# A change to a kernel

A Trainium2 kernel in raw Bass. Each change is traced through the code before it is run; then its result is given, and at the end why.

## The inputs

From the reference program:

~~~python
D_MODEL = 1024
BATCH = 1
SEQ = 256
DEPTH = 2
N_META = 16
DN_HEADS = 4
DN_DK = 128
DN_DV = 128
DN_KEY = DN_HEADS * DN_DK
DN_VAL = DN_HEADS * DN_DV
CONV_W = 4
CHUNK = 64
SA_HEADS = 8
SA_DH = 64
SA_W = SA_HEADS * SA_DH
IDX_HEADS = 8
IDX_DH = 64
K_MAX = 256
Q_BLOCK = 128
ROPE_THETA = 10000.0
MIX_W = DN_VAL + SA_W
N_GROUPS = 4
EXP_PER_GROUP = 8
N_EXPERTS = N_GROUPS * EXP_PER_GROUP
TOP_K_IN_GROUP = 2
D_EXPERT = 256
DEEPNORM_ALPHA = (2.0 * DEPTH) ** 0.25
DEEPNORM_BETA = (8.0 * DEPTH) ** -0.25
SPLIT_SIZES = (DN_KEY, DN_KEY, DN_VAL, DN_VAL, DN_HEADS, DN_HEADS,
               SA_W, SA_W, SA_W, IDX_HEADS * IDX_DH, IDX_DH, IDX_HEADS)
SPLIT_POINTS = tuple(int(s) for s in np.cumsum(SPLIT_SIZES)[:-1])
D_IN_PROJ = int(sum(SPLIT_SIZES))
VALUE_COLS = (2, 8)
F32 = jnp.float32
MEM_LEN = 256
NSA_HEADS = 8
NSA_GROUPS = 2
NSA_HEAD_DIM = 64
CMP_BLOCK = 32
CMP_STRIDE = 16
CMP_HIDDEN = 4 * NSA_HEAD_DIM
SEL_BLOCK = 64
N_SEL = 16
WINDOW = 512
GLA_HEADS = 4
def setup_inputs(seed=0):
    out = dict(first_inputs(seed))
    for name, value in second_inputs(seed + 1).items():
        if name != "x":
            out[name + "_2"] = value
    return out
def setup_inputs(seed=0):
    import zlib
    import numpy as np
    out = dict(_drawn_inputs(seed))
    spreads = {}
    factors = {'dn_norm_g': 5.228,
     'b_grp': 5.007,
     'b_rtr': 4.242,
     'ln_mix_2': 5.64,
     'b_merge_2': 8.0,
     'nsa_q_norm_2': 8.0,
     'nsa_k_norm_2': 8.0,
     'cmp_pe_2': 29.596,
     'gla_b_gate_2': 8.0,
     'gla_norm_2': 8.0,
     'mem_norm_2': 8.0,
     'mem_q_norm_2': 8.0,
     'mem_k_norm_2': 8.0,
     'ln_mlp_2': 3.414}
    for name, (base, spread) in spreads.items():
        noise = np.random.default_rng([zlib.crc32(name.encode()), seed]).standard_normal(out[name].shape)
        drawn = base * np.exp(spread * noise) if base else spread * noise
        out[name] = jnp.asarray(drawn.astype(out[name].dtype))
    for name, factor in factors.items():
        out[name] = (out[name] * factor).astype(out[name].dtype)
    return out
~~~

## The kernel

This version passes the check below. Parts that the changes do not touch are left out, as marked.

~~~python
from contextlib import ExitStack
import numpy as np
import concourse.bass as bass
from concourse import mybir
F32 = mybir.dt.float32
I32 = mybir.dt.int32
ALU = mybir.AluOpType
ACT = mybir.ActivationFunctionType
AX = mybir.AxisListType
P = 128
D = 1024
KT = D // P
DEPTH = 2
N_META = 16
SEQ = 256
T = SEQ + N_META
TILES = [(0, 16), (16, 128), (144, 128)]
TOP_K = SEQ // 4
# ... lines 19 to 25 left out
BIG = 1e30
# ... lines 27 to 36 left out
    def add(self, name, slot, dmas=1):
        before = self.last_in_slot[slot]
# ... lines 39 to 46 left out
        before = self.chunks[name][2]
        return None if before is None else (self.used, before)
def constants():
    i = np.arange(P)
    c = {}
    c["ident"] = np.eye(P)
# ... lines 53 to 60 left out
    c["causal"] = np.stack([(t[None, :] <= (t0 + i)[:, None]) for t0, _ in TILES], 1)
# ... lines 62 to 86 left out
    w_in = A["w_in"].rearrange("l (k p) n -> l p k n", p=P)
    for c in range(AHEAD):
        w = m.W[:, c, :].rearrange("p (k n) -> p k n", k=KT)
        nc.sync.dma_start(w, w_in[l, :, :, 512 * c:512 * c + 512]).then_inc(m.ahead, 16)
def projection_time(n):
    if n < 12:
# ... lines 93 to 103 stand in the diff
    W, ring, ps = m.W, m.ring, m.ps
    plan = [("conv", f"in{c}", 128 * j, 4 * c + j) for c in range(3) for j in range(4)]
    plan += [("bai", "in8", 0, j) for j in range(3)]
    plan += [("rope", "in8", 16, 0)]
    plan += [("rope", "in7", 128 * j, 1 + j) for j in range(4)]
    plan += [("rope", "in4", 128 * j, 5 + j) for j in range(4)]
    plan += [("rope", "in5", 128 * j, 9 + j) for j in range(4)]
    plan += [("sv", "in6", 0, j) for j in range(3)]
    plan += [("z", "in3", 128 * j, j) for j in range(4)]
    taker = {"conv": "act", "z": "act", "rope": "act", "sv": "act", "bai": "dve"}
    rope_dst = [m.ikT[:, :]] + [x[:, j, :] for x in (m.iqT, m.sqT, m.skT) for j in range(4)]
    turned = [(m.ikT[:, :].unsqueeze(1), 1), (m.iqT[:, :, :], 5), (m.sqT[:, :, :], 9), (m.skT[:, :, :], 13)]
    def taken(n):
        who = taker[plan[n][0]]
        return (S["proj_by_act"] if who == "act" else S["proj_by_dve"]), sum(taker[p[0]] == who for p in plan[:n + 1])
    def on_sync(sp):
        pr = m.prm
# ... lines 121 to 126 left out
        for r0, n, ap in src:
            sp.dma_start(pr[r0:r0 + n, :], ap).then_inc(S["params_loaded"], 16)
        bc = m.rows
        sp.dma_start(bc[:, 0:4], A["a_log"].rearrange("l (a n) -> l a n", a=1)[l].to_broadcast([P, 4])).then_inc(S["rows_loaded"], 16)
        sp.dma_start(bc[:, 4:8], A["dt_bias"].rearrange("l (a n) -> l a n", a=1)[l].to_broadcast([P, 4])).then_inc(S["rows_loaded"], 16)
        sp.dma_start(bc[:, 8:12], A["b_grp"].rearrange("l (a n) -> l a n", a=1)[l].to_broadcast([P, 4])).then_inc(S["rows_loaded"], 16)
        sp.dma_start(bc[:, 12:44], A["b_rtr"].rearrange("l (a n) -> l a n", a=1)[l].to_broadcast([P, 32])).then_inc(S["rows_loaded"], 16)
# ... lines 134 to 169 left out
        swap(1)
        load("in6")
        swap(2)
        load("in3")
        swap(3)
# ... lines 175 to 185 stand in the diff
            if chunk == "in0":
                pe.wait_ge(m.ahead, l * (16 * AHEAD) + 16 * AHEAD)
            elif chunk != last_chunk and int(chunk[2:]) >= AHEAD:
                pe.wait_ge(*ring.arrived(chunk))
            last_chunk = chunk
# ... lines 191 to 193 left out
            for k in range(KT):
                st = dict(start=(k == 0), stop=(k == KT - 1))
                if kind == "sv":
                    t0, nt = TILES[idx]
                    mm = nc.tensor.matmul(bank[0:nt, 0:512], m.hT[:, k, t0:t0 + nt], w[:, k, :], **st)
                elif kind == "bai":
                    t0, nt = TILES[idx]
# ... lines 201 to 206 left out
    def on_scalar(act):
# ... lines 208 to 211 left out
        for n, (kind, chunk, c0, idx) in enumerate(plan):
            if kind != "bai":
                yield projection_time(n) + 3.9
                act.wait_ge(S["proj"], n + 1)
                src = ps[n % 2]
                if kind == "conv":
                    if idx >= 3:
                        act.wait_ge(S["conv"], idx - 2)
                    nc.scalar.activation(m.xpad[:, idx % 3, 3:3 + T], src[:, 0:T], ACT.Copy).then_inc(S["proj_by_act"], 1)
                    convs.append(idx)
                elif kind == "z":
                    nc.scalar.activation(m.zT[:, idx, :], src[:, 0:T], ACT.Copy).then_inc(S["proj_by_act"], 1)
                elif kind == "rope":
                    nc.scalar.activation(rope_dst[idx], src[:, 0:T], ACT.Copy).then_inc(S["proj_by_act"], 1)
                    act.drain().then_inc(S["rope_in"], 1)
                else:
                    nt = TILES[idx][1]
                    nc.scalar.activation(m.sv[0:nt, idx, :], src[0:nt, 0:512], ACT.Copy).then_inc(S["proj_by_act"], 1)
            if len(convs) > 1 or (convs and kind != "conv"):
                yield projection_time(n) + 4.0
                silu(convs.pop(0))
        assert not convs
    def on_vector(dve):
        yield 0
        dve.wait_ge(S["params_turned"], 1)
        nc.vector.tensor_copy(m.prmT[:, 0:81], ps[7][:, 0:81])
        dve.drain().then_inc(S["params_copied"], 1)
        for n, (kind, chunk, c0, idx) in enumerate(plan):
            if kind == "conv":
                yield projection_time(n) + 4.2
                dve.wait_ge(S["proj_by_act"], idx + 1)
# ... lines 243 to 255 left out
            elif kind == "rope" and idx in (0, 4, 8, 12):
                yield projection_time(n) + 7.0
# ... lines 258 to 262 left out
                nc.vector.tensor_tensor(swapped, swapped, m.sin[:, :].unsqueeze(1).to_broadcast([P, w, T]), ALU.mult)
                yield projection_time(n) + 8.0
                nc.vector.tensor_tensor(x, x, m.cos[:, :].unsqueeze(1).to_broadcast([P, w, T]), ALU.mult)
                yield projection_time(n) + 9.0
# ... lines 267 to 269 left out
            elif kind == "bai":
                yield projection_time(n) + 2.0
                dve.wait_ge(S["proj"], n + 1)
                nt = TILES[idx][1]
# ... lines 274 to 278 left out
def delta_rule(nc, m, S, ctx):
    ps = m.ps
    H = 4
    q4, k4, v4 = m.qkvT[:, 0:4, :], m.qkvT[:, 4:8, :], m.qkvT[:, 8:12, :]
    def sb(name, shape):
        return ctx.enter_context(nc.sbuf_tensor(name, shape, F32))
# ... lines 285 to 294 left out
    for s in range(2):
        b = Buffers()
        b.eG, b.kb, b.vb, b.kd, b.dif, b.L, b.A, b.LT, b.LM1, b.X, b.Y = [sb(f"d{s}_{i}", [P, H, P]) for i in range(11)]
# ... lines 298 to 304 left out
    def over_cols(ap, n, w):
        return ap.unsqueeze(2).to_broadcast([n, H, w])
    def over_heads(ap, n, w):
        return ap.unsqueeze(1).to_broadcast([n, H, w])
# ... lines 309 to 314 left out
    def end_time(c, k):
        return level_time(c, steps(TILES[c][1]) + 1) + k
# ... lines 317 to 339 left out
    def chunk_on_tensor(pe, c, t0, n):
# ... lines 341 to 355 left out
        for h in range(H):
            nc.tensor.transpose(lo[0:n, h * P:(h + 1) * P], k4[:, h, t0:t0 + n], m.ident[:, :])
        for h in range(H):
            mm = nc.tensor.transpose(hi[0:n, h * P:(h + 1) * P], v4[:, h, t0:t0 + n], m.ident[:, :])
# ... lines 360 to 369 left out
        for h in range(H):
            nc.tensor.transpose(lo[0:n, h * P:h * P + n], b.L[0:n, h, 0:n], m.ident[0:n, 0:n])
        for h in range(H):
            mm = nc.tensor.transpose(hi[0:n, h * P:h * P + n], b.A[0:n, h, 0:n], m.ident[0:n, 0:n])
        mm.then_inc(S[f"d_LAT{s}"], 1)
        q, qy = earlier(c, 0), earlier(c, 1)
        for v in range(1, steps(n) + 1):
            yield level_time(c, v)
            pe.wait_ge(S[f"d_X{s}"], q + v)
            for h in range(H):
                mm = nc.tensor.matmul(lo[0:n, h * P:h * P + n], b.LM[v % 2][0:n, h, 0:n], b.X[0:n, h, 0:n], start=True, stop=True)
# ... lines 381 to 391 left out
        yield end_time(c, 0)
# ... lines 393 to 398 left out
        yield end_time(c, 3)
# ... lines 400 to 405 left out
        yield end_time(c, 6)
# ... lines 407 to 413 left out
    def on_scalar(act):
# ... lines 415 to 420 left out
        nc.scalar.activation(gt[:, 0, :, :], m.bai[:, :, 0:4], ACT.Exp, scale=-1.0)
        nc.scalar.activation(gt[:, 1, 0, :], m.rows[:, 0:4], ACT.Exp)
        nc.scalar.activation(gt[:, 3, :, :], gt[:, 3, :, :], ACT.Exp, scale=-1.0)
        act.drain()
        nc.scalar.activation(gt[:, 3, :, :], gt[:, 3, :, :], ACT.Ln, bias=1.0).then_inc(S["d_gexp"], 1)
        for j in range(8):
            yield 56.0 + 0.3 * j
            act.wait_ge(S["d_norms"], j + 1)
            nc.scalar.activation(sq[:, j, :], norm_bank(j)[:, 0:T], ACT.Ln, bias=m.eps6[:, 0:1]).then_inc(S["d_ln"], 1)
        yield 59.0
        act.drain()
        nc.scalar.activation(sq[:, :, :], sq[:, :, :], ACT.Exp, scale=-0.5).then_inc(S["d_rnorm"], 1)
        yield from together([chunk_on_scalar(act, c, t0, n) for c, (t0, n) in enumerate(TILES)])
# ... lines 434 to 436 left out
        for h in range(H):
            act.wait_ge(S["d_onorm"], h + 1)
            nc.scalar.activation(sq[:, 4 + h, :], ps[2 + h][:, 0:T], ACT.Ln, bias=m.eps6[:, 0:1], scale=1.0 / P)
        act.drain()
        nc.scalar.activation(sq[:, 4:8, :], sq[:, 4:8, :], ACT.Exp, scale=-0.5).then_inc(S["d_ornorm"], 1)
    def chunk_on_scalar(act, c, t0, n):
# ... lines 443 to 446 left out
        nc.scalar.activation(b.dif[0:n, :, 0:n], b.dif[0:n, :, 0:n], ACT.Exp)
        nc.scalar.activation(b.eG[:, :, 0:n], b4(b.lo, P, n), ACT.Exp)
        nc.scalar.activation(egc[0:n, s, 0, :], gc[0:n, s, :], ACT.Exp)
        nc.scalar.activation(egc[0:n, s, 1, :], egc[0:n, s, 3, :], ACT.Exp)
# ... lines 451 to 453 left out
        nc.scalar.activation(b.AT[0:n, :, 0:n], b4(b.hi, n, n), ACT.Copy)
        q = earlier(c, 0)
        for v in range(1, steps(n) + 1):
            yield level_time(c, v + 0.25)
            act.wait_ge(S[f"d_LX{s}"], q + v)
            nc.scalar.activation(b.Pm[0:n, :, 0:n], b4(b.lo, n, n), ACT.Copy)
            act.drain().then_inc(S[f"d_P{s}"], 1)
        yield end_time(c, 1.5)
        act.wait_ge(S[f"d_wu{s}"], i)
        nc.scalar.activation(b.wT[:, :, 0:n], b4(b.lo, P, n), ACT.Copy)
        nc.scalar.activation(b.u[0:n, :, :], b4(b.hi, n), ACT.Copy)
        act.drain().then_inc(S[f"d_wu_sb{s}"], 1)
        if c == 2:
            yield end_time(c, 4)
            act.drain()
            nc.scalar.activation(m.zT[:, :, :], m.zT[:, :, :], ACT.Silu)
            act.drain().then_inc(S["d_z"], 1)
        yield end_time(c, 8)
        act.wait_ge(S[f"d_oS{s}"], i)
        nc.scalar.activation(oT[:, :, t0:t0 + n], b4(b.lo, P, n), ACT.Copy)
        act.drain().then_inc(S["d_oT"], 1)
    def on_vector(dve):
# ... lines 476 to 478 left out
        nc.vector.tensor_tensor(gt[:, 2, :, :], a, m.rows[:, 4:8].unsqueeze(1).to_broadcast([P, 3, H]), ALU.add)
# ... lines 480 to 491 left out
        nc.vector.reciprocal(beta[:, :, :], gt[:, 0, :, :])
        nc.vector.scalar_tensor_tensor(gate[:, :, :], gt[:, 2, :, :], -1.0,
                                       gt[:, 1, 0:1, :].to_broadcast([P, 3, H]), ALU.mult, ALU.mult)
# ... lines 495 to 500 left out
        yield from together([chunk_on_vector(dve, c, t0, n) for c, (t0, n) in enumerate(TILES)])
# ... lines 502 to 509 left out
        nc.vector.tensor_tensor(m.mixT[:, 0:4, :], oT[:, :, :], m.zT[:, :, :], ALU.mult)
    def chunk_on_vector(dve, c, t0, n):
# ... lines 512 to 521 left out
        nc.vector.tensor_tensor(b.dif[0:n, :, 0:n], over_cols(gc[0:n, s, :], n, n), GB[0:n, :, 0:n], ALU.subtract)
        nc.vector.tensor_tensor(egc[0:n, s, 3, :].unsqueeze(2), GB[0:n, :, n - 1:n], gc[0:n, s, :].unsqueeze(2), ALU.subtract)
# ... lines 524 to 529 left out
        nc.vector.tensor_copy(etot[:, s, :].unsqueeze(2), b.eG[:, :, n - 1:n])
# ... lines 531 to 545 left out
        idn = over_heads(m.ident[0:n, 0:n], n, n)
        nc.vector.tensor_tensor(b.X[0:n, :, 0:n], b.L[0:n, :, 0:n], over_heads(m.level0[0:n, 0:n], n, n), ALU.mult)
        dve.drain()
        nc.vector.tensor_tensor(b.X[0:n, :, 0:n], idn, b.X[0:n, :, 0:n], ALU.subtract)
# ... lines 550 to 556 left out
        nc.vector.tensor_tensor(b.Y[0:n, :, 0:n], idn, b.Y[0:n, :, 0:n], ALU.subtract)
        dve.drain().then_inc(S[f"d_Y{s}"], 1)
        q, qp = earlier(c, 0), earlier(c, -1)
        for v in range(1, steps(n) + 1):
# ... lines 561 to 564 left out
            if v < steps(n):
                dve.wait_ge(S[f"d_YP{s}"], qp + v)
                nc.vector.tensor_tensor(b.X[0:n, :, 0:n], b.X[0:n, :, 0:n], b4(b.lo, n, n), ALU.subtract)
                dve.drain().then_inc(S[f"d_X{s}"], 1)
            dve.wait_ge(S[f"d_PY{s}"], q + v)
            nc.vector.tensor_tensor(b.Y[0:n, :, 0:n], b.Y[0:n, :, 0:n], b4(b.hi, n, n), ALU.subtract)
            dve.drain().then_inc(S[f"d_Y{s}"], 1)
        yield end_time(c, 4.5)
        dve.wait_ge(S[f"d_wu_sb{s}"], i)
        dve.wait_ge(S[f"d_wS{s}"], i)
        nc.vector.tensor_tensor(b.vn[0:n, :, :], b.u[0:n, :, :], b4(b.lo, n), ALU.subtract)
        dve.drain().then_inc(S[f"d_vnew{s}"], 1)
        yield end_time(c, 8)
        dve.wait_ge(S[f"d_oS{s}"], i)
        nc.vector.tensor_tensor(St[:, :, :], St[:, :, :], etot[:, s, :].unsqueeze(2).to_broadcast([P, H, P]), ALU.mult)
        dve.drain()
# ... lines 581 to 589 stand in the diff
    def sb(name, shape):
        return ctx.enter_context(nc.sbuf_tensor(name, shape, F32))
    score = sb("s_score", [P, T])
    work = sb("s_work", [P, T])
    top = sb("s_top", [P, 8])
    keep = sb("s_keep", [P, T])
# ... lines 596 to 609 stand in the diff
            ns = t0 + n
            for h in range(NH):
                q = (c - 1) * NH + h
                yield RANK_START[c] + 1.2 * h
                if q == 0:
                    pe.wait_ge(S["rope_out"], 2)
                    pe.wait_ge(S["d_ln"], 6)
                if q >= 2:
# ... lines 618 to 654 stand in the diff
                    mm = nc.tensor.matmul(ps[7][half(h), h // 2 * P:h // 2 * P + n], m.sv[0:w, j, h * 64:(h + 1) * 64],
                                          pT[0:w, h % 2, j, 0:n], start=(j == 0), stop=(j == c))
                mm.then_inc(S["s_pv"], 1)
    def on_scalar(act):
        for c in (1, 2):
            t0, n = TILES[c]
            ns = t0 + n
            for h in range(NH):
                q = (c - 1) * NH + h
                yield RANK_START[c] + 1.2 * h + 0.6
                act.wait_ge(S["s_idx"], q + 1)
# ... lines 666 to 687 stand in the diff
                yield at + 23.9 + 2.2 * h
# ... lines 689 to 699 stand in the diff
        for c in (1, 2):
            t0, n = TILES[c]
            ns = t0 + n
            at = RANK_START[c]
            caus = m.causal[0:n, c, 0:ns]
            mask = bias[0:n, c - 1, 0:ns]
            for h in range(NH):
                q = (c - 1) * NH + h
                yield at + 1.2 * h + 1.0
                dve.wait_ge(S["s_rel"], q + 1)
                wi = m.bai[0:n, c, 8 + h:9 + h]
                if h == 0:
                    nc.vector.tensor_scalar(score[0:n, 0:ns], rel[0:n, 0, 0:ns], wi, None, ALU.mult)
# ... lines 713 to 726 stand in the diff
                dve.drain()
            yield at + 18.5
            nc.vector.scalar_tensor_tensor(keep[0:n, 0:ns], work[0:n, 0:ns], -2 * BIG, caus, ALU.is_lt, ALU.mult)
# ... lines 730 to 749 stand in the diff
            dve.drain()
            nc.vector.tensor_reduce(mx[0:n, :], lg[0:n, :, 0:ns], AX.X, ALU.max)
# ... lines 752 to 757 stand in the diff
            dve.drain().then_inc(S["s_den"], 1)
    return on_tensor, on_scalar, on_vector
def interleave(*streams):
    for _ in together(streams):
        pass
def together(streams):
    order = [next(s, None) for s in streams]
    while any(o is not None for o in order):
        at, i = min((o, i) for i, o in enumerate(order) if o is not None)
        yield at
# ... lines 768 to 786 left out
def layer_norm_steps(nc, m, signals, g0, b0):
# ... lines 788 to 798 left out
    def on_scalar(act, centred_ready):
# ... lines 800 to 803 left out
        nc.scalar.activation(m.rstd[:, :], m.ps[1][:, 0:T], ACT.Ln, bias=m.eps5[:, 0:1])
        act.drain()
        nc.scalar.activation(m.rstd[:, :], m.rstd[:, :], ACT.Exp, scale=-0.5).then_inc(rstd, 1)
    def on_vector(dve, centred_ready):
        dve.wait_ge(mean, 1)
        for k in range(KT):
            nc.vector.tensor_tensor(centred[:, k, :], m.hT[:, k, :], m.ps[0][:, 0:T], ALU.subtract).then_inc(centred_ready, 1)
# ... lines 811 to 822 left out
def mix_and_route(nc, m, l, A, S):
    W, ring, ps = m.W, m.ring, m.ps
    with ExitStack() as ctx:
        def sb(name, shape):
            return ctx.enter_context(nc.sbuf_tensor(name, shape, F32))
# ... lines 828 to 831 left out
        both = sb("r_both", [P, 3, 32])
# ... lines 833 to 836 left out
        row = sb("r_row", [1, 80])
# ... lines 838 to 840 left out
        with nc.Block() as block:
            @block.sync
            def _(sp):
# ... lines 844 to 853 left out
                for c, slot in ((0, 2), (1, 0)):
                    assert ring.chunks[f"out{c}"][0] == slot
# ... lines 856 to 859 left out
            def _(pe):
                for n in range(KT):
# ... lines 862 to 867 left out
                    for k in range(KT):
                        mm = nc.tensor.matmul(ps[n % 4][:, 0:T], w[:, k, n % 4 * P:n % 4 * P + P], m.mixT[:, k, :], start=(k == 0), stop=(k == KT - 1))
# ... lines 870 to 874 left out
                for c, (t0, n) in enumerate(TILES):
# ... lines 876 to 878 left out
                for c, (t0, n) in enumerate(TILES):
# ... lines 880 to 903 left out
            def _(act):
                on_act(act, S["n1_centred"])
                for c, (t0, n) in enumerate(TILES):
# ... lines 907 to 910 left out
                    for q in ((0, 1, 2, 3), (4, 5), ())[c]:
# ... lines 912 to 914 left out
                        nc.scalar.activation(rows, ps[q % 2][0:nt, :].rearrange("t (p k) -> t p k", k=KT), ACT.Copy).then_inc(S["r_rows_sb"], 1)
            @block.vector
            def _(dve):
# ... lines 918 to 923 left out
                for c, (t0, n) in enumerate(TILES):
                    dve.wait_ge(S["r_logit"], c + 1)
                    lg, col = r[0:n, 0, :], r[0:n, 2, :]
# ... lines 927 to 1010 left out
def experts(nc, m, l, A, S):
    ring, ps = m.ring, m.ps
    NB_ROW = MAX_GROUPS * BLOCKS_GROUP
    G = BLOCKS_GROUP
    with ExitStack() as ctx:
        def sb(name, shape):
            return ctx.enter_context(nc.sbuf_tensor(name, shape, F32))
# ... lines 1018 to 1037 left out
        with nc.Block() as block:
# ... lines 1039 to 1119 left out
            def _(act):
                n = later(act)
                def copy_tokens(g):
                    act.wait_ge(S["e_gather0"], g + 1)
                    nc.scalar.activation(hs[:, 0:4, :], ps[0][:, :].rearrange("p (k s) -> p k s", k=4), ACT.Copy)
# ... lines 1125 to 1129 left out
                def results(g):
                    act.wait_ge(S["e_down"], g + 1)
                    act.wait_ge(S["e_part"], g * KT + KT)
                    for h in range(2):
                        nc.scalar.activation(y[:, 512 * h:512 * h + 512], ps[4 + h][:, :], ACT.Copy)
# ... lines 1135 to 1145 left out
            def _(dve):
                n = later(dve)
                dve.drain().then_inc(S["e_y_free"], 2)
                def select():
                    nc.vector.tensor_tensor(eq[:, :, :, :], m.slot_of[:, :, :].unsqueeze(3).to_broadcast([P, 3, 2, P]),
                                            m.count[:, :].unsqueeze(1).unsqueeze(1).to_broadcast([P, 3, 2, P]), ALU.is_equal)
# ... lines 1152 to 1179 left out
                for c, (t0, nt) in enumerate(TILES):
                    nc.vector.scalar_tensor_tensor(spot[0:nt, c, :], ps[6][0:nt, 32 * c:32 * c + 32], float(SLOTS_BLOCK), m.shift[0:nt, :], ALU.is_le, ALU.mult)
                dve.drain()
                for c, (t0, nt) in enumerate(TILES):
                    nc.vector.tensor_tensor(spot[0:nt, c, :], spot[0:nt, c, :], ps[6][0:nt, 32 * c:32 * c + 32], ALU.add)
                dve.drain()
                for c, (t0, nt) in enumerate(TILES):
                    nc.vector.tensor_tensor(spot[0:nt, c, :], spot[0:nt, c, :], m.slot0[0:nt, :], ALU.add)
                dve.drain()
                for c, (t0, nt) in enumerate(TILES):
                    nc.vector.tensor_tensor(place[0:nt, c, :, :], spot[0:nt, c, :].unsqueeze(1).to_broadcast([nt, 2, 32]), m.pick[0:nt, c, :, :], ALU.mult)
                dve.drain()
                for c, (t0, nt) in enumerate(TILES):
                    nc.vector.tensor_reduce(m.val[0:nt, c, 0:2], place[0:nt, c, :, :], AX.X, ALU.add)
                dve.drain()
                for c, (t0, nt) in enumerate(TILES):
# ... lines 1196 to 1198 left out
                for c, (t0, nt) in enumerate(TILES):
                    nc.vector.tensor_tensor(spread[0:nt, c, :, :], m.ones[0:nt, :].unsqueeze(1).to_broadcast([nt, 4, P]),
                                            m.val[0:nt, c, :].unsqueeze(2).to_broadcast([nt, 4, P]), ALU.mult)
# ... lines 1202 to 1228 left out
                dve.drain()
                nc.vector.tensor_copy(m.hT[:, :, :], m.yT[:, :, :])
                dve.drain().then_inc(S["n2_ready"], 1)
                on_dve(dve, S["n2_centred"])
SEMS1 = """params_loaded params_turned params_copied rows_loaded proj proj_by_act proj_by_dve rope_in rope_swapped rope_out conv conv_silu
# ... lines 1234 to 1239 stand in the diff
e_sel e_gather0 e_gather1 e_hs0 e_hs1 e_up e_sil e_hid e_turn e_hidT e_down e_y e_y_free e_back e_part n2_ready n2_centred n2_mean n2_squares n2_var n2_rstd""".split()
def clear(nc, signals, ring):
    for s in signals + list(ring.loaded) + [ring.used]:
        nc.sync.sem_clear(s)
    nc.all_engine_barrier()
def first_block(nc, ps, xT, A, x, meta):
    with ExitStack() as ctx:
        def sb(name, shape):
            return ctx.enter_context(nc.sbuf_tensor(name, shape, F32))
# ... lines 1249 to 1253 left out
        m.ps, m.xT = ps, xT
        K = load_constants(nc, ctx, C)
        m.ident, m.ones, m.mean_w, m.cum = K["ident"], K["ones"], K["mean_w"], K["cum"]
        m.incl, m.level0, m.levelsT = K["incl"], K["level0"], K["levelsT"]
        m.causal, m.cos, m.sin = K["causal"], K["cos"], K["sin"]
        m.rank4, m.rank8, m.before, m.count, m.slot_id = K["rank4"], K["rank8"], K["before"], K["count"], K["slot_id"]
        m.W = sb("W", [P, SLOTS, SLOT])
        m.prm = sb("prm", [P, P])
# ... lines 1262 to 1268 left out
        assert DEPTH == 2
        m.ahead = sem("ahead")
        turned, copied = sem("turned"), sem("copied")
        with nc.sbuf_tensor("x_tok", [P, 3, D], F32) as xt, nc.Block() as block:
            @block.sync
            def _(sp):
                sp.dma_start(xt[0:N_META, 0, :], meta[:, :]).then_inc(start, 16)
# ... lines 1276 to 1279 left out
            def _(pe):
                pe.wait_ge(start, 48)
                for k in range(KT):
                    if k >= 4:
                        pe.wait_ge(copied, k - 3)
                    for c, (t0, n) in enumerate(TILES):
                        mm = nc.tensor.transpose(m.ps[k % 4][:, t0:t0 + n], xt[0:n, c, k * P:(k + 1) * P], m.ident[0:n, 0:n])
# ... lines 1287 to 1298 left out
        S = signals
        with nc.Fori(0, DEPTH) as l:
            with nc.sbuf_tensor("mixT", [P, 8, T], F32) as m.mixT:
                with ExitStack() as lay:
# ... lines 1303 to 1307 left out
                    m.sqT = lsb("sqT", [P, 4, T])
                    m.skT = lsb("skT", [P, 4, T])
                    m.iqT = lsb("iqT", [P, 4, T])
                    m.ikT = lsb("ikT", [P, T])
                    m.sv = lsb("sv", [P, 3, 512])
# ... lines 1313 to 1337 left out
        nc.vector.tensor_copy(m.xT[:, :, :], m.hT[:, :, N_META:T])
# ... lines 1339 to 1346 left out
def constants2():
    i = np.arange(P)
    c = {"ident": np.eye(P), "mean_w": np.full((P, P), 1.0 / D), "mean128": np.full((P, P), 1.0 / P)}
# ... lines 1350 to 1358 left out
    c["causal_bias"] = np.where(t[None, None, :] <= qpos[:, :, None], 0.0, -BIG)
    ends = np.arange(N_CMP) * 16 + 31
    c["cmp_mask"] = ends[None, None, :] <= qpos[:, :, None]
    c["cmp_bias"] = np.where(c["cmp_mask"], 0.0, -BIG)
    inv = np.power(np.float32(500000.0), -np.arange(8, dtype=np.float32) / np.float32(8)).astype(np.float32)
    c["inv_freq"] = np.where(i % 64 < 16, inv[i % 8], 0.0)[:, None]
    sums = np.zeros((P, 9, P))
# ... lines 1366 to 1403 left out
        self.ring, self.items, self.at = ring, items, 0
# ... lines 1405 to 1430 left out
        ring.add(name, slot, dmas=len(dmas))
# ... lines 1432 to 1480 left out
def project2(nc, m, l, A, S, loads):
    ring, ps, W = m.ring, m.ps, m.W
# ... lines 1483 to 1499 left out
    with nc.Block() as block:
        @block.sync
        def _(sp):
# ... lines 1503 to 1506 left out
            for r0, n, ap in [(0, 8, v("ln_mix_2")), (8, 24, A["b_merge_2"].rearrange("l b (t f) -> l (b t) f", f=P)[l]),
# ... lines 1508 to 1510 left out
                sp.dma_start(pr[r0:r0 + n, :], ap).then_inc(S["params_loaded"], 16)
            for a in (0, 64):
                sp.dma_start(pr[51:52, a:a + 64], v("nsa_q_norm_2", 64)).then_inc(S["params_loaded"], 16)
                sp.dma_start(pr[52:55, a:a + 64], kn[l, :, :]).then_inc(S["params_loaded"], 16)
# ... lines 1515 to 1519 left out
        def _(pe):
            pe.wait_ge(S["params_loaded"], 16 * 12)
            nc.tensor.transpose(ps[6][:, 0:87], m.prm[0:87, :], m.ident[0:87, 0:87]).then_inc(S["params_turned"], 1)
# ... lines 1523 to 1545 left out
        def _(act):
            on_act(act)
            for i in range(1, len(plan), 2):
                act.wait_ge(S["p_mm"], i + 1)
                rows, cols = shape(i)
                nc.scalar.activation(plan[i][3], ps[i % 6][0:rows, 0:cols], ACT.Copy).then_inc(S["p_act"], 1)
        @block.vector
        def _(dve):
            dve.wait_ge(S["params_turned"], 1)
# ... lines 1555 to 1561 left out
def heads2(nc, m, l, A, S, loads):
    ring, ps, W = m.ring, m.ps, m.W
    with ExitStack() as ctx:
        def sb(name, shape):
            return ctx.enter_context(nc.sbuf_tensor(name, shape, F32))
# ... lines 1567 to 1577 left out
        with nc.Block() as block:
# ... lines 1579 to 1584 left out
            def _(pe):
# ... lines 1586 to 1623 left out
                nc.tensor.matmul(ps[6][:, 0:N_CMP], m.ident[:, :], kq[:, 4, :], start=False, stop=True).then_inc(S["h_krope"], 1)
# ... lines 1625 to 1700 left out
def native_sparse(nc, m, S, ctx):
    ps = m.ps
    def sb(name, shape):
        return ctx.enter_context(nc.sbuf_tensor(name, shape, F32))
# ... lines 1705 to 1709 left out
    pT = sb("n_pT", [P, 2, 4, P])
# ... lines 1711 to 1715 left out
    def on_tensor(pe):
        for u, (c, g) in enumerate(GROUP):
            hs = slice(64 * g, 64 * g + 64)
            ns = P * (c + 1)
# ... lines 1720 to 1725 left out
            for r in range(4):
# ... lines 1727 to 1733 left out
                nc.tensor.matmul(ps[r % 2][:, S2:S2 + ns], qh, m.qk[hs, 5, 0:ns], start=True, stop=True).then_inc(S["n_logit"], 1)
# ... lines 1735 to 1757 left out
    def on_scalar(act):
# ... lines 1759 to 1762 left out
        for u, (c, g) in enumerate(GROUP):
            ns = P * (c + 1)
# ... lines 1765 to 1786 left out
            nc.scalar.activation(m.o_nsa[hs, :, c * P:(c + 1) * P], out_bank[hs, :].rearrange("p (r q) -> p r q", r=4), ACT.Copy).then_inc(S["n_out"], 1)
    def on_vector(dve):
# ... lines 1789 to 1796 left out
        for u, (c, g) in enumerate(GROUP):
            ns = P * (c + 1)
            for r in range(4):
                yield order(u, r + 0.3)
                dve.wait_ge(S["n_logit"], 4 * u + r + 1)
                nc.vector.tensor_tensor(p[:, r, :, 0:ns], ps[r % 2][:, :].rearrange("p (y s) -> p y s", y=2)[:, :, 0:ns],
                                        m.causal_bias[:, c, 0:ns].unsqueeze(1).to_broadcast([P, 2, ns]), ALU.add).then_inc(S["n_bias"], 1)
# ... lines 1804 to 1838 left out
def memory2(nc, m, S, ctx, room):
    ring, ps, W = m.ring, m.ps, m.W
    def sb(name, shape):
        return ctx.enter_context(nc.sbuf_tensor(name, shape, F32))
# ... lines 1843 to 1847 left out
    v, p, pT = take(2, 512), take(4, S2), take(2, 2, P)
# ... lines 1849 to 1901 left out
    def on_scalar(act):
# ... lines 1903 to 1919 left out
        for c in range(2):
# ... lines 1921 to 1928 left out
            nc.scalar.activation(m.o_mem[:, :, c * P:(c + 1) * P], B[0][:, :].rearrange("p (h q) -> p h q", h=4), ACT.Copy).then_inc(S["m_out"], 1)
    def on_vector(dve):
# ... lines 1931 to 1939 left out
        for c in range(2):
# ... lines 1941 to 1953 left out
            for h in range(4):
# ... lines 1955 to 1959 left out
                nc.vector.tensor_copy(pT[:, h % 2, :, :], B[2 + h % 2][:, 0:256].rearrange("p (j q) -> p j q", j=2)).then_inc(S["m_pT_sb"], 1)
    return on_tensor, on_scalar, on_vector
def gated_linear(nc, m, S, ctx, room, first):
    ps = m.ps
    def sb(name, shape):
        return ctx.enter_context(nc.sbuf_tensor(name, shape, F32))
# ... lines 1966 to 2026 left out
    def on_scalar(act):
# ... lines 2028 to 2047 left out
        for h in range(4):
            yield END + 1.5 + h
            act.wait_ge(S["g_o"], h + 1)
            nc.scalar.activation(oT[:, h, :], B[h % 2][:, 0:S2], ACT.Copy).then_inc(S["g_o_sb"], 1)
# ... lines 2052 to 2109 left out
        self.room, self.at = room, 0
# ... lines 2111 to 2117 left out
def merge_memory(nc, m, S, gate):
    ring, W, bank, b = m.ring, m.W, m.ps[3], MERGED[0]
# ... lines 2120 to 2143 left out
    def on_scalar(act):
        for n in range(KT):
            yield order(n, 1.5)
            act.wait_ge(S["x_branch"], n + 1)
            nc.scalar.activation(gate[:, :], bank[:, 0:S2], ACT.Sigmoid, bias=m.prmT[:, 8 + KT * b + n:9 + KT * b + n]).then_inc(S["x_gate"], 1)
# ... lines 2149 to 2178 left out
def merge2(nc, m, l, A, S, loads):
    ring, ps, W = m.ring, m.ps, m.W
    with ExitStack() as ctx:
        def sb(name, shape):
            return ctx.enter_context(nc.sbuf_tensor(name, shape, F32))
# ... lines 2184 to 2187 left out
        with nc.Block() as block:
# ... lines 2189 to 2229 left out
            def _(act):
                for q in range(KT, 3 * KT):
# ... lines 2232 to 2235 left out
                    nc.scalar.activation(gate[:, q % 2, :], ps[q % 2][:, 0:S2], ACT.Sigmoid, bias=m.prmT[:, col:col + 1]).then_inc(S["x_gate"], 1)
# ... lines 2237 to 2250 left out
    ring, ps, W = m.ring, m.ps, m.W
# ... lines 2252 to 2258 left out
        def sb(name, shape):
            return ctx.enter_context(nc.sbuf_tensor(name, shape, F32))
# ... lines 2261 to 2324 left out
def second_block(nc, ps, xT, A, out):
    with ExitStack() as ctx:
        def sb(name, shape, dt=F32):
            return ctx.enter_context(nc.sbuf_tensor(name, shape, dt))
# ... lines 2329 to 2332 left out
        m.ps, m.xT = ps, xT
        K = load_constants(nc, ctx, C, "2")
        m.ident, m.mean_w, m.mean128, m.mean64 = K["ident"], K["mean_w"], K["mean128"], K["mean64"]
        m.rot, m.causal_bias, m.cmp_mask, m.cmp_bias = K["rot"], K["causal_bias"], K["cmp_mask"], K["cmp_bias"]
        m.inv_freq, m.sums, m.pairs = K["inv_freq"], K["sums"], K["pairs"]
        m.ones = sb("ones2", [1, P])
        m.W = sb("W2", [P, SLOTS, SLOT])
        m.prm = sb("prm2", [P, P])
# ... lines 2341 to 2353 left out
        with nc.sbuf_tensor("mem_tok", [P, 2, D], F32) as mt, nc.sbuf_tensor("pos_i", [P, S2], I32) as pos_i, \
                nc.sbuf_tensor("ang", [P, 4, S2], F32) as ang, nc.sbuf_tensor("turns", [P, S2], I32) as turns, nc.Block() as block:
            @block.sync
            def _(sp):
                sp.dma_start(mt[:, :, :], A["mem_2"].rearrange("a (t p) d -> p (a t) d", p=P)).then_inc(mem_loaded, 16)
                sp.dma_start(pos_i[:, :], A["positions_2"].to_broadcast([P, S2])).then_inc(pos_loaded, 16)
# ... lines 2360 to 2422 left out
        S = signals
# ... lines 2424 to 2454 left out
        with nc.sbuf_tensor("out_tok", [P, 2, D], F32) as ot, nc.Block() as block:
            @block.tensor
            def _(pe):
                for i in range(4):
                    t, half = i // 2, i % 2
# ... lines 2460 to 2479 left out
        ps = [ctx.enter_context(nc.psum_tensor(f"bank{i}", [P, 512], F32)) for i in range(8)]
# ... lines 2481 to 2497 left out
~~~

## The check

Each version is built for the chip and then run in the instruction-level simulator with its race detector on. The run must end, and the outputs must be finite and agree with the reference within bounds. A version can fail by a data race, a semaphore race, a deadlock, NaN or inf, wrong values, a read of memory that it has not written, or a refusal by the build. The simulator fills memory that was never written with NaN and refuses most reads of bytes that still belong to an earlier tile.

## Change 1, to the kernel above

~~~diff
--- before.py
+++ after.py
@@ -93,11 +93,13 @@
         return 4.0 * n
     if n < 15:
         return 48.0 + 2.0 * (n - 12)
+    if n < 20:
+        return 54.0 + 4.0 * (n - 15)
     if n < 28:
-        return 54.0 + 4.0 * (n - 15)
+        return 75.0 + 5.0 * (n - 20)
     if n < 31:
-        return 112.0 + 12.0 * (n - 28)
-    return 148.0 + 5.0 * (n - 31)
+        return 122.0 + 8.0 * (n - 28)
+    return 150.0 + 8.0 * (n - 31)
 def projections(nc, m, l, A, S):
     w_in = A["w_in"].rearrange("l (k p) n -> l p k n", p=P)
     w_out = A["w_out"].rearrange("l (k p) n -> l p k n", p=P)
@@ -175,11 +177,11 @@
         load("out0")
         load("out1")
     def on_tensor(pe):
-        yield 0
-        pe.wait_ge(S["params_loaded"], 16 * 6)
-        nc.tensor.transpose(ps[7][:, 0:81], m.prm[0:81, :], m.ident[0:81, 0:81]).then_inc(S["params_turned"], 1)
         last_chunk = None
         for n, (kind, chunk, c0, idx) in enumerate(plan):
+            if n == 2:
+                pe.wait_ge(S["params_loaded"], 16 * 6)
+                nc.tensor.transpose(ps[7][:, 0:81], m.prm[0:81, :], m.ident[0:81, 0:81]).then_inc(S["params_turned"], 1)
             yield projection_time(n)
             slot = ring.chunks[chunk][0]
             w = W[:, slot, :].rearrange("p (k n) -> p k n", k=KT)
@@ -581,9 +583,8 @@
         nc.vector.tensor_tensor(St[:, :, :], St[:, :, :], b4(b.hi, P), ALU.add)
         dve.drain().then_inc(S["d_state"], 1)
     return on_tensor, on_scalar, on_vector
-RANK_START = {1: 80.0, 2: 98.0}
-ATTEND_ORDER = (1, 2, 0)
-ATTEND_START = (116.0, 157.0, 198.0)
+RANK_START = {1: 80.0, 2: 92.0}
+ATTEND_START = {1: 120.0, 2: 161.0}
 def sparse_attention(nc, m, S, ctx):
     ps = m.ps
     NH = 8
@@ -596,14 +597,19 @@
     bias = sb("s_bias", [P, 2, T])
     mx = sb("s_mx", [P, NH])
     den = sb("s_den", [P, NH])
+    M = N_META
+    short = sb("s_short", [M, 2, NH, M])
+    short_bias = sb("s_short_bias", [M, M])
+    short_mx = sb("s_short_mx", [M, 2, NH])
     room, at = m.W[:, SLOTS - 1, :], NH * T
     lg = room[:, 0:at].rearrange("p (h t) -> p h t", h=NH)
     rel = room[:, at:at + 2 * T].rearrange("p (h t) -> p h t", h=2)
     pT = room[:, at + 2 * T:at + 2 * T + 6 * P].rearrange("p (h j t) -> p h j t", h=2, j=3)
-    RANKED = [t0 + n > TOP_K for t0, n in TILES]
-    assert RANKED == [False, True, True]
+    assert TILES[0] == (0, M) and M <= TOP_K
     def half(h):
         return slice(64 * (h % 2), 64 * (h % 2) + 64)
+    def turn_bank(a, h):
+        return ps[0] if a and h % 2 else ps[6]
     def on_tensor(pe):
         for c in (1, 2):
             t0, n = TILES[c]
@@ -618,37 +624,60 @@
                     pe.wait_ge(S["s_rel"], q - 1)
                 nc.tensor.matmul(ps[6 + h % 2][0:n, 0:ns], m.iqT[half(h), h // 2, t0:t0 + n], m.ikT[half(h), 0:ns],
                                  start=True, stop=True).then_inc(S["s_idx"], 1)
-        for a, c in enumerate(ATTEND_ORDER):
+        for c in (1, 2):
             t0, n = TILES[c]
             ns = t0 + n
-            at = ATTEND_START[a]
+            at = ATTEND_START[c]
+            a = c - 1
             for h in range(NH):
                 q = a * NH + h
                 yield at + h
                 if q == 0:
                     pe.wait_ge(S["rope_out"], 4)
                     pe.wait_ge(S["s_rel"], 2 * NH)
-                if h < 2 and a:
-                    pe.wait_ge(S["s_pT_sb"], a * NH)
-                    pe.wait_ge(S["s_out"], a)
+                if a and h < 2:
+                    pe.wait_ge(S["s_pT_sb"], NH)
+                    pe.wait_ge(S["s_out"], 1)
                 if h >= 2:
                     pe.wait_ge(S["s_logit_sb"], q - 1)
                 nc.tensor.matmul(ps[6 + h % 2][0:n, 0:ns], m.sqT[half(h), h // 2, t0:t0 + n], m.skT[half(h), h // 2, 0:ns],
                                  start=True, stop=True).then_inc(S["s_logit"], 1)
+            if a == 0:
+                yield at + 9.5
+                pe.wait_ge(S["s_logit_sb"], NH)
+                for h in range(NH):
+                    mm = nc.tensor.matmul(ps[6][0:M, M * h:M * h + M], m.sqT[half(h), h // 2, 0:M], m.skT[half(h), h // 2, 0:M], start=True, stop=True)
+                mm.then_inc(S["s_short_logit"], 1)
+                yield at + 17
+                pe.wait_ge(S["s_short_prob"], 1)
+                for h in range(NH):
+                    mm = nc.tensor.transpose(ps[6][0:M, M * h:M * h + M], short[:, 0, h, :], m.ident[0:M, 0:M])
+                mm.then_inc(S["s_short_pT"], 1)
+                yield at + 19
+                pe.wait_ge(S["proj_by_act"], 12 + 13 + 1)
+                pe.wait_ge(S["s_short_pT_sb"], 1)
+                for h in range(NH):
+                    mm = nc.tensor.matmul(ps[7][half(h), h // 2 * M:h // 2 * M + M], m.sv[0:M, 0, h * 64:(h + 1) * 64], short[:, 1, h, :], start=True, stop=True)
+                mm.then_inc(S["s_short_pv"], 1)
             for h in range(NH):
                 q = a * NH + h
                 yield at + 23 + 2.2 * h
                 if h == 0:
                     pe.wait_ge(S["s_prob"], a + 1)
-                if h:
+                if a == 0 and h:
                     pe.wait_ge(S["s_pT_sb"], q)
+                if a and h == 1:
+                    pe.wait_ge(S["proj_by_act"], 12 + 13 + 3 + 4)
+                if a and h >= 2:
+                    pe.wait_ge(S["s_pT_sb"], q - 1)
                 for j in range(c + 1):
                     s0, w = TILES[j]
-                    mm = nc.tensor.transpose(ps[6][0:w, j * P:j * P + n], lg[0:n, h, s0:s0 + w], m.ident[0:n, 0:n])
+                    mm = nc.tensor.transpose(turn_bank(a, h)[0:w, j * P:j * P + n], lg[0:n, h, s0:s0 + w], m.ident[0:n, 0:n])
                 mm.then_inc(S["s_pT"], 1)
                 yield at + 24.5 + 2.2 * h
                 if q == 0:
                     pe.wait_ge(S["proj_by_act"], 12 + 13 + 3)
+                    pe.wait_ge(S["s_short_out"], 1)
                 pe.wait_ge(S["s_pT_sb"], q + 1)
                 for j in range(c + 1):
                     w = TILES[j][1]
@@ -666,22 +695,32 @@
                 if q >= 2:
                     act.wait_ge(S["s_acc"], q - 1)
                 nc.scalar.activation(rel[0:n, h % 2, 0:ns], ps[6 + h % 2][0:n, 0:ns], ACT.Relu, scale=0.125).then_inc(S["s_rel"], 1)
-        for a, c in enumerate(ATTEND_ORDER):
+        for c in (1, 2):
             t0, n = TILES[c]
             ns = t0 + n
-            at = ATTEND_START[a]
+            at = ATTEND_START[c]
+            a = c - 1
             yield at + 11
             act.wait_ge(S["s_max"], a + 1)
             for h in range(NH):
                 yield at + 11 + 0.75 * h
                 nc.scalar.activation(lg[0:n, h, 0:ns], lg[0:n, h, 0:ns], ACT.Exp, bias=mx[0:n, h:h + 1],
                                      accum_out=den[0:n, h:h + 1])
+                if a == 0 and h == 4:
+                    act.wait_ge(S["s_short_in"], 1)
+                    nc.scalar.activation(short[:, 0, :, :], short[:, 0, :, :], ACT.Exp).then_inc(S["s_short_exp"], 1)
             act.drain().then_inc(S["s_exp"], 1)
             yield at + 18
             act.wait_ge(S["s_den"], a + 1)
             for h in range(NH):
                 yield at + 18 + 0.5 * h
                 nc.scalar.activation(lg[0:n, h, 0:ns], lg[0:n, h, 0:ns], ACT.Copy, scale=den[0:n, h:h + 1])
+                if a == 0 and h == 1:
+                    act.wait_ge(S["s_short_pT"], 1)
+                    nc.scalar.activation(short[:, 1, :, :], ps[6][0:M, 0:NH * M].rearrange("s (h t) -> s h t", h=NH), ACT.Copy).then_inc(S["s_short_pT_sb"], 1)
+                if a == 0 and h == 6:
+                    act.wait_ge(S["s_short_pv"], 1)
+                    nc.scalar.activation(m.mixT[:, 4:8, 0:M], ps[7][:, 0:4 * M].rearrange("p (h t) -> p h t", h=4), ACT.Copy).then_inc(S["s_short_out"], 1)
             act.drain().then_inc(S["s_prob"], 1)
             for h in range(NH):
                 q = a * NH + h
@@ -689,11 +728,9 @@
                 act.wait_ge(S["s_pT"], q + 1)
                 if q >= 2:
                     act.wait_ge(S["s_pv"], q - 1)
-                for j in range(c + 1):
-                    w = TILES[j][1]
-                    i = nc.scalar.activation(pT[0:w, h % 2, j, 0:n], ps[6][0:w, j * P:j * P + n], ACT.Copy)
-                i.then_inc(S["s_pT_sb"], 1)
-            yield at + 41.5
+                nc.scalar.activation(pT[:, h % 2, 0:c + 1, 0:n], turn_bank(a, h)[:, 0:(c + 1) * P].rearrange("p (j t) -> p j t", j=c + 1)[:, :, 0:n],
+                                     ACT.Copy).then_inc(S["s_pT_sb"], 1)
+            yield at + 42
             act.wait_ge(S["s_pv"], a * NH + NH)
             nc.scalar.activation(m.mixT[:, 4:8, t0:t0 + n], ps[7][:, :].rearrange("p (h t) -> p h t", h=4)[:, :, 0:n], ACT.Copy).then_inc(S["s_out"], 1)
     def on_vector(dve):
@@ -713,14 +750,14 @@
                 else:
                     nc.vector.scalar_tensor_tensor(score[0:n, 0:ns], rel[0:n, h % 2, 0:ns], wi, score[0:n, 0:ns], ALU.mult, ALU.add)
                 dve.drain().then_inc(S["s_acc"], 1)
-            yield at + 10
+            yield at + 10.5
             nc.vector.tensor_scalar(mask, caus, -1.0, BIG, ALU.add, ALU.mult)
             nc.vector.tensor_tensor(score[0:n, 0:ns], score[0:n, 0:ns], caus, ALU.mult)
             dve.drain()
             nc.vector.tensor_tensor(work[0:n, 0:ns], score[0:n, 0:ns], mask, ALU.add)
             dve.drain()
             for r in range(TOP_K // 8):
-                yield at + 10.5 + r
+                yield at + 10.6 + r
                 nc.vector.max(top[0:n, :], work[0:n, 0:ns])
                 dve.drain()
                 nc.vector.match_replace(work[0:n, 0:ns], top[0:n, :], work[0:n, 0:ns], -3 * BIG)
@@ -730,20 +767,20 @@
             dve.drain()
             nc.vector.tensor_scalar(mask, keep[0:n, 0:ns], -1.0, BIG, ALU.add, ALU.mult)
             dve.drain()
-        for a, c in enumerate(ATTEND_ORDER):
+        yield ATTEND_START[1] - 1
+        nc.vector.tensor_scalar(short_bias[:, :], m.causal[0:M, 0, 0:M], -1.0, BIG, ALU.add, ALU.mult)
+        dve.drain()
+        for c in (1, 2):
             t0, n = TILES[c]
             ns = t0 + n
-            at = ATTEND_START[a]
-            mask = bias[0:n, c - 1 if RANKED[c] else 0, 0:ns]
-            if not RANKED[c]:
-                yield at
-                nc.vector.tensor_scalar(mask, m.causal[0:n, c, 0:ns], -1.0, BIG, ALU.add, ALU.mult)
-                dve.drain()
+            at = ATTEND_START[c]
+            a = c - 1
+            mask = bias[0:n, a, 0:ns]
             for h in range(NH):
                 q = a * NH + h
                 yield at + h + 0.6
                 if a and h == 0:
-                    dve.wait_ge(S["s_pT"], a * NH)
+                    dve.wait_ge(S["s_pT"], NH)
                 dve.wait_ge(S["s_logit"], q + 1)
                 nc.vector.scalar_tensor_tensor(lg[0:n, h, 0:ns], ps[6 + h % 2][0:n, 0:ns], 0.125, mask, ALU.mult, ALU.add).then_inc(S["s_logit_sb"], 1)
             yield at + 9
@@ -752,6 +789,25 @@
             dve.drain()
             nc.vector.tensor_scalar(mx[0:n, :], mx[0:n, :], -1.0, None, ALU.mult)
             dve.drain().then_inc(S["s_max"], 1)
+            if a == 0:
+                yield at + 12
+                dve.wait_ge(S["s_short_logit"], 1)
+                w = short[:, 0, :, :]
+                nc.vector.scalar_tensor_tensor(w, ps[6][0:M, 0:NH * M].rearrange("s (h t) -> s h t", h=NH), 0.125,
+                                               short_bias[:, :].unsqueeze(1).to_broadcast([M, NH, M]), ALU.mult, ALU.add)
+                dve.drain()
+                nc.vector.tensor_reduce(short_mx[:, 0, :], w, AX.X, ALU.max)
+                dve.drain()
+                nc.vector.tensor_tensor(w, w, short_mx[:, 0, :].unsqueeze(2).to_broadcast([M, NH, M]), ALU.subtract)
+                dve.drain().then_inc(S["s_short_in"], 1)
+                yield at + 15.5
+                dve.wait_ge(S["s_short_exp"], 1)
+                nc.vector.tensor_reduce(short_mx[:, 1, :], w, AX.X, ALU.add)
+                dve.drain()
+                nc.vector.reciprocal(short_mx[:, 1, :], short_mx[:, 1, :])
+                dve.drain()
+                nc.vector.tensor_tensor(w, w, short_mx[:, 1, :].unsqueeze(2).to_broadcast([M, NH, M]), ALU.mult)
+                dve.drain().then_inc(S["s_short_prob"], 1)
             yield at + 17
             dve.wait_ge(S["s_exp"], a + 1)
             nc.vector.reciprocal(den[0:n, :], den[0:n, :])
@@ -1234,6 +1290,7 @@
 d_squares d_norms d_ln d_rnorm d_normed d_gin d_gexp d_oT d_state d_z d_osq d_onorm d_ornorm
 d_gcum0 d_gc0 d_dif0 d_decay0 d_kv0 d_kv_sb0 d_kk0 d_LA0 d_LAT0 d_X0 d_Y0 d_LX0 d_P0 d_PY0 d_YP0 d_wu0 d_wu_sb0 d_wS0 d_vnew0 d_oS0
 d_gcum1 d_gc1 d_dif1 d_decay1 d_kv1 d_kv_sb1 d_kk1 d_LA1 d_LAT1 d_X1 d_Y1 d_LX1 d_P1 d_PY1 d_YP1 d_wu1 d_wu_sb1 d_wS1 d_vnew1 d_oS1
+s_short_logit s_short_in s_short_exp s_short_prob s_short_pT s_short_pT_sb s_short_pv s_short_out
 s_idx s_rel s_acc s_logit s_logit_sb s_max s_exp s_den s_prob s_pT s_pT_sb s_pv s_out
 o_mm o_added n1_ready n1_centred n1_mean n1_squares n1_var n1_rstd n1_done r_logit r_exp_in r_exp r_masks r_rows r_rows_sb r_counts r_ranks r_nb r_starts r_ended r_spread r_token_row r_table
 e_up_free e_down_free e_up_in0 e_up_in1 e_up_in2 e_up_in3 e_down_in0 e_down_in1 e_down_in2 e_down_in3
~~~

### Trace

1. Inventory, in diff order.
- `projection_time`: n≥20 re-timed; emission order only.
- Projection `on_tensor`: the params transpose into `ps[7]` moves to just before projection 2.
- `RANK_START[2]` goes 98→92; attention tile 0 leaves the main loop, leaving starts 120 and 161.
- New `short`, `short_bias`, `short_mx` on 16 partitions; `turn_bank` picks `ps[0]` or `ps[6]`.
- PE: short logits, transposes and PV in `ps[6]`/`ps[7]`; new waits for the second turn bank.
- ACT: short exp, two short copies, one merged pT copy.
- DVE: short bias and softmax; rank yields nudged.
- Eight new semaphore names in `SEMS1`.

2. Params move. PE now emits projections 0 and 1, then waits `params_loaded` 96 and transposes. DVE waits `params_turned` at time 0. Could projection 0 or 1 need DVE first? ACT copies for idx<3 take no `conv` wait, and the transpose precedes projection 2's `yield`, so PE reaches it. `ps[7]` is not one of the projection banks `ps[n % 2]`. Closed.

3. Plan counts: conv 12, bai 3, rope 13, sv 3, z 4. ACT copies total 32. Thus `12 + 13 + 1` is sv tile 0, `12+13+3` all of sv, and `12+13+3+4` all z copies. Z projection n=34 is emitted at 150+24=174 and copied at 177.9. The PE wait for 32 is emitted at 161+23+2.2=186.2, later than both. It therefore also covers every ACT reader of `ps[0]`, and bai readers are far earlier. The delta rule's output norms use `ps[2 + h]`; its `lo`/`hi` bank assignment is left out.

4. Re-timed rope. Groups end at n=15, 19, 23, 27, at 54, 70, 90, 110. DVE handles them near 61, 77, 97, 117. Index matmuls at 80 wait `rope_out` 2; logits at 120 wait `rope_out` 4. Both are emitted after their producers.

5. Rank order. DVE tile 1 selection is emitted at 90.6+r up to 97.6, then 98.5; tile 2's accumulation (nominal 93) follows only then. ACT q=10, at 92+2.4+0.6=95.0, waits `s_acc` 9, which DVE emits after 98.5. Does DVE before 98.5 need ACT after 95? Rope group 3 at 97 needs copy n=23, ACT 93.9: ahead of q=10. Copy n=24 is at 98.9. PE q=12 at 96.8 waits `s_rel` 11 and stalls likewise; projection n=25 is at 100. The remaining candidates are delta-rule steps, placed by `level_time`, whose lines are left out. A delta ACT step between 95 and 98.5 feeding DVE in that window would form a cycle; the printed lines do not show one. This stays a risk.

6. Short path, emission times from 120.
- PE +9.5 waits `s_logit_sb` 8, so DVE has finished `ps[6]` and `ps[7]`, then writes `ps[6][0:16, 0:128]`.
- DVE +12 reads it, drains after each step, increments `s_short_in`.
- ACT waits that at +14 (h=4), exponentiates, increments `s_short_exp`.
- DVE +15.5 sums, inverts, multiplies, increments `s_short_prob`; its `s_exp` wait comes after, at +17.
- PE +17 transposes over `ps[6]`; `s_short_prob` follows the DVE read.
- ACT at +18.5 copies to `short[:, 1]`; PE +19 waits it and sv tile 0, which ACT emitted at 125.9.
- ACT at +21 copies `ps[7][:, 0:64]` to `mixT[:, 4:8, 0:16]`; PE waits `s_short_out` before main PV.
No cycle appears. Both 64-partition halves of `ps[7]` are written by even and odd heads. Transpose gives s by t, and `sv` contracts over s: values are right. The causal diagonal keeps each sum positive.

7. Short logits for even heads contract on partitions 0-63, odd ones on 64-127, all into `ps[6]`. The PSUM page of the Trainium skill says different row tiles writing one bank × quadrant together collide, and the main logits alternate banks by parity. That is a genuine silicon hazard. Whether the check sees it is unclear: these are consecutive matmuls on one engine, with matmuls completing in program order, and no accumulation is open. It counts as a second risk.

8. Merged copy `pT[:, h % 2, 0:c + 1, 0:n]` reads all partitions, yet transpose j=0 writes only 16. Are rows 16-127 written? For `ps[6]`, the tile 2 index matmuls wrote `[0:128, 0:272]`, covering columns 0-255 for c=1. For c=2, logits again wrote 0-271 and j=1, j=2 write all 128 rows at 128-383. For `ps[0]`, projections wrote columns 0-271 on 128 partitions. The stale values are finite, and PE uses `pT[0:w]` only. The room needs 2176+544+768=3488 elements per partition, under the eight 512-wide blocks of a slot (4096).

9. Turn buffers at a=1: h=0 uses `ps[6]` after `s_prob` 2. h=1 uses `ps[0]` after 32 copies. h=2, q=10, waits `s_pT_sb` 9: h=0's bank copied. h=7 waits 14, so h=5 is done. At a=0 the single bank waits for `s_pT_sb` q each time. ACT guards pT with `s_pv` q-1. `lg` is rewritten only after `s_pT` 8.

10. Removed waits. With tile 0 gone, a is 0 or 1; `s_out` 1 still guards `ps[7]`. PE waits it at 161, ACT emits it at 162, behind `s_pv` 8 from PE 159.9. The z copy at 161.9 needs PE n=32, at 158. Delta ordering in that one-unit gap is again left out. The unguarded Silu on `zT` relies on z copies preceding it on ACT, now 177.9 instead of 166.9; `end_time` is not printed either.

11. Operands: ACT and DVE read PSUM, fp32 throughout, one PSUM input each. The new SBUF is about 1.2 KiB per partition; the total cannot be formed. The names are added to the list that is created and cleared.

12. Weighing: no printed line produces a failure. The riskiest new access is the full-partition read of a partly transposed bank, closed by earlier 128-row matmuls over those columns. The remaining doubt is emission order against unseen delta times (a hang if it fails), then the row-tile bank sharing. The forecast is a pass.

Verdict before the run: it passes the check (chance of passing: 69 in 100).

### Result

The version failed with a data race.

~~~text
PsumBankConflict: PSUM bank conflict (core 0): PE WRITE(bank6) and the earlier PE WRITE(bank6) both use PSUM bank 6, partitions 0-31, and nothing orders them: the earlier instruction is PE instruction #512 and engine PE is only synchronized with PE instructions through #507. PSUM collision: two Tensor Engine matmuls from different row tiles (stationary operands at SBUF partitions 0 and 64, tiling mode 64x32) write the same PSUM bank quadrant (partitions 0-15 and 0-15) without ordering. The PE array runs different row tiles of one tiling mode concurrently; on trn2 this is NRT error 1004 (PSUM_COLLISION) at 4 or more fp32 columns per matmul and silently wrong sums at 1-2 columns.
Prior Instruction I-911 :  PE Matmult wait:S[s_logit_sb]>=8 out=[dt.float32@bank6_set:[[512, 16], [1, 16]]] in=[dt.float32@skT_set:[[1088, 64], [1, 16]], dt.float32@sqT_set:[[1088, 64], [1, 16]]] start_tensor_calc=True stop_tensor_calc=True tile_size=(64, 32) tile_position=(0, 0) 
Current Instruction I-912 :  PE Matmult out=[dt.float32@bank6_set+16:[[512, 16], [1, 16]]] in=[dt.float32@skT_set+69632:[[1088, 64], [1, 16]], dt.float32@sqT_set+69632:[[1088, 64], [1, 16]]] start_tensor_calc=True stop_tensor_calc=True tile_size=(64, 32) tile_position=(64, 0) 
~~~

## Trying a fix

Step 7 found this fault. I-911 is the short logit matmul of head 0, tile position (0, 0); I-912 is head 1, at (64, 0) from column 16. Both write bank6, partitions 0-15, with no wait between. The repair here gives each row tile its own bank, as the main logits do.

~~~diff
--- before.py
+++ after.py
@@ -647,5 +647,5 @@
                 pe.wait_ge(S["s_logit_sb"], NH)
                 for h in range(NH):
-                    mm = nc.tensor.matmul(ps[6][0:M, M * h:M * h + M], m.sqT[half(h), h // 2, 0:M], m.skT[half(h), h // 2, 0:M], start=True, stop=True)
+                    mm = nc.tensor.matmul(ps[6 + h % 2][0:M, M * h:M * h + M], m.sqT[half(h), h // 2, 0:M], m.skT[half(h), h // 2, 0:M], start=True, stop=True)
                 mm.then_inc(S["s_short_logit"], 1)
                 yield at + 17
@@ -794,6 +794,6 @@
                 dve.wait_ge(S["s_short_logit"], 1)
                 w = short[:, 0, :, :]
-                nc.vector.scalar_tensor_tensor(w, ps[6][0:M, 0:NH * M].rearrange("s (h t) -> s h t", h=NH), 0.125,
-                                               short_bias[:, :].unsqueeze(1).to_broadcast([M, NH, M]), ALU.mult, ALU.add)
+                for h in range(NH):
+                    nc.vector.scalar_tensor_tensor(short[:, 0, h, :], ps[6 + h % 2][0:M, M * h:M * h + M], 0.125, short_bias[:, :], ALU.mult, ALU.add)
                 dve.drain()
                 nc.vector.tensor_reduce(short_mx[:, 0, :], w, AX.X, ALU.max)
~~~

Even heads now write ps[6] and odd heads ps[7]; the wait for s_logit_sb 8 frees both. The eight DVE reads finish before s_short_prob, which PE awaits before reusing either bank. The short transposes and PV all contract from partition 0, so they stay in one row tile. One increment on the last matmul relies on completion in program order. The larger doubt is a later fault in emission order against unseen delta steps, or in the full-partition pT copy; a pass is likelier. Chance of passing: 75 in 100.

The patched version read memory that it had not written, or went out of bounds.

~~~text
RuntimeError: Attempt to read data for sbuf tensor zT (id: 34) accessed memory that's partially uninitialized
~~~

### A second try, on top of the first

The run shows that the bank6 fault is gone and that another, which it hid, now shows: zT is read partly unwritten. The first reader of zT is ACT's Silu over m.zT[:, :, :], emitted at end_time(2, 4) and ordered behind the four z copies only by its place on ACT and the drain right before it. Those copies stand at projection_time(n) + 3.9 for n = 31 to 34. The last stood at 148 + 15 + 3.9 = 166.9 in the passing kernel; "return 150.0 + 8.0 * (n - 31)" moves it to 177.9. The body of end_time rests on left-out lines, but the Silu likely falls between those times. The repair must put all four copies before it. Restoring the old tail is surer than delaying the Silu, which would also delay the oT copy behind it.

~~~diff
--- before.py
+++ after.py
@@ -100,5 +100,5 @@
     if n < 31:
         return 122.0 + 8.0 * (n - 28)
-    return 150.0 + 8.0 * (n - 31)
+    return 148.0 + 5.0 * (n - 31)
 def projections(nc, m, l, A, S):
     w_in = A["w_in"].rearrange("l (k p) n -> l p k n", p=P)
~~~

The z copies return to 151.9 through 166.9, the times that the passing kernel used with the same delta times, so the Silu follows them. The projections at 148 through 163 follow sv at 138. PE at 161 waits for s_out, which ACT emits at 162, ahead of the copy at 166.9, so no cycle appears there. The wait for 32 copies at 186.2 still holds. Unseen delta steps around the shortened rank phase, or a still hidden fault later in attention, remain the risk. Chance of passing: 84 in 100.

The patched version passed the check.

The run confirms both patches together: the first alone failed, the second was not run without the first, and the patched version was not run on a chip. They cure both faults: each row tile has its own bank, and the z copies precede the Silu. Given up is the later z tail. "would also delay the oT copy" is not certain: that copy comes at `end_time(c, 8)`, four units after `end_time(c, 4)`. The Silu's `yield end_time(c, 4)` still has no guard against later z copies.

## Why change 1 failed

Two rules decide the case. The Trainium skill's PSUM page says that different row tiles may not write one PSUM bank at the same time; disjoint columns do not help. Before the change, tile 0 went through the main logits loop, whose `ps[6 + h % 2]` alternates with `half(h)` and so gave each bank one row tile.

A chip is at risk from this too. The PSUM page reports error 1004 at four or more fp32 columns per matmul, and each short logit matmul writes 16.

The second rule concerns emission. The `yield` values fix the order of instructions on an engine, and a drain before the Silu waits only for what was emitted earlier. A z copy emitted later cannot have filled `zT` for it. The earlier tail kept the last copy ahead. The message names `zT` but not the instruction that reads it, and the Silu's time rests on `level_time` and `steps`, whose lines are left out; that the reader is the Silu is inferred from the printed lines and from the cure. On that reading the two runs bracket the Silu: with the earlier tail it follows the last z copy, and with the tail of change 1 it reads before `zT` is whole.

The trace in hindsight. Step 7 found the exact place and then let it go. It discounted the hazard because of "matmuls completing in program order" and because no accumulation was open. Neither answers it. Completion order does not stop two row tiles from overlapping: the Trainium skill's TensorE page shows them starting about 4 ns apart. A collision needs no open accumulation. The printed code settled this fault, yet step 12 said that no printed line produces a failure, which is false, and ranked the bank sharing below a doubt about emission order.

Step 10 also held the second fault. It set 177.9 against 166.9 for the last z copy, named the unguarded Silu, and left the matter open, saying that `end_time` is not printed. That is false: the body of `end_time` is printed, and it is `level_time` and `steps`, on which it rests, that are left out. The two patched runs together indicate that the order had indeed turned over. Step 12 weighed emission order against unseen delta times only as "a hang if it fails"; here it failed as a read of unwritten memory.

The doubt of step 5 concerned the rank timing. The patched version keeps that timing and runs to the end, so it has no such hang. The new SBUF of step 11 is 288 fp32 elements, or 1152 bytes, per partition, nearer 1.1 KiB than 1.2.

To carry over. When matmuls with K of 64 or less are packed into one PSUM bank, check the start partition of each operand: matmuls from different row tiles of one tiling mode that would write the same 32-partition quadrant of that bank need separate banks, or a wait or an explicit drain between them, even on one engine and at disjoint columns. When emission times move, check also every reader on the same engine that relies on its place behind a writer: a drain covers only what was emitted before it.
